# A change to a kernel

A Trainium2 kernel in raw Bass. Each change is traced through the code before it is run; then its result is given, and at the end why.

## The inputs

From the reference program:

~~~python
D_MODEL = 1024
BATCH = 1
SEQ = 1024
DEPTH = 1
D_CONV = D_MODEL // 2
D_ATTN = D_MODEL - D_CONV
D_MIX = D_CONV + D_ATTN
HEAD_DIM = 64
N_HEADS = D_ATTN // HEAD_DIM
CONV_GROUPS = D_CONV // HEAD_DIM
CONV_WIDTH = 3
ROPE_DIM = HEAD_DIM // 4
ROPE_THETA = 500000.0
N_IDX_HEADS = 8
IDX_DIM = 64
TOPK_MAX = 256
Q_BLOCK = 128
EPS = 1e-6
kernel_name = "hybrid_conv_dsa_parallel_heads"
SPLIT_SIZES = [D_CONV, D_CONV, D_CONV, D_CONV,
               D_ATTN, D_ATTN, D_ATTN, D_ATTN,
               N_IDX_HEADS * IDX_DIM, IDX_DIM, N_IDX_HEADS]
D_IN = sum(SPLIT_SIZES)
_drawn_inputs = setup_inputs
def setup_inputs(seed: int = 0) -> dict:
    key = jax.random.key(seed)
    ks = jax.random.split(key, 14)
    f32 = jnp.float32
    x = jax.random.normal(ks[0], (BATCH, SEQ, D_MODEL), f32)
    c = jax.random.normal(ks[1], (BATCH, D_MODEL), f32)
    offsets = jax.random.randint(ks[2], (BATCH, 1), 0, 1024, dtype=jnp.int32)
    positions = (jnp.arange(SEQ, dtype=jnp.int32)[None, :] + offsets).astype(jnp.int32)
    w_ada = jax.random.normal(ks[3], (D_MODEL, 3 * D_MODEL), f32) * (0.5 * D_MODEL ** -0.5)
    b_ada = jax.random.normal(ks[4], (3 * D_MODEL,), f32) * 0.1
    norm_in = 1.0 + 0.05 * jax.random.normal(ks[5], (D_MODEL,), f32)
    w_in = jax.random.normal(ks[6], (D_MODEL, D_IN), f32) * (D_MODEL ** -0.5)
    conv_w = jax.random.normal(ks[7], (CONV_WIDTH, D_CONV), f32) * (CONV_WIDTH ** -0.5)
    conv_b = jax.random.normal(ks[8], (D_CONV,), f32) * 0.02
    gn_conv = 1.0 + 0.05 * jax.random.normal(ks[9], (D_CONV,), f32)
    gn_attn = 1.0 + 0.05 * jax.random.normal(ks[10], (D_ATTN,), f32)
    w_out = jax.random.normal(ks[11], (D_MIX, D_MODEL), f32) * (D_MIX ** -0.5)
    norm_f = 1.0 + 0.05 * jax.random.normal(ks[12], (D_MODEL,), f32)
    return {"x": x, "c": c, "positions": positions, "w_ada": w_ada, "b_ada": b_ada,
            "norm_in": norm_in, "w_in": w_in, "conv_w": conv_w, "conv_b": conv_b,
            "gn_conv": gn_conv, "gn_attn": gn_attn, "w_out": w_out, "norm_f": norm_f}
def setup_inputs(seed=0):
    import zlib
    import numpy as np
    out = dict(_drawn_inputs(seed))
    spreads = {}
    factors = {'conv_b': 8.0, 'gn_conv': 7.071, 'gn_attn': 7.071}
    for name, (base, spread) in spreads.items():
        noise = np.random.default_rng([zlib.crc32(name.encode()), seed]).standard_normal(out[name].shape)
        drawn = base * np.exp(spread * noise) if base else spread * noise
        out[name] = __import__('jax').numpy.asarray(drawn.astype(out[name].dtype))
    for name, factor in factors.items():
        out[name] = (out[name] * factor).astype(out[name].dtype)
    return out
~~~

## The kernel

This version passes the check below. Parts that the changes do not touch are left out, as marked.

~~~python
from contextlib import ExitStack
import numpy as np
import concourse.bass as bass
from concourse import mybir
P = 128
D = 1024
S = 1024
KT = D // P
NB = S // P
HD = 64
NH = 8
NIH = 8
NT = 4
ROPE = 16
TOPK = 256
ROUND = 8
HALF = 512
EPS = 1e-6
IDX_SCALE = float(HD) ** -0.5 * float(NIH) ** -0.5
ATT_SCALE = float(HD) ** -0.5
TAKEN = -3.0e38
FUTURE = -3.3e38
BIG = 1.0e30
MAGIC = 1.5 * 2.0 ** 23
PI = 3.1415925
# ... lines 26 to 29 left out
ALU = mybir.AluOpType
ACT = mybir.ActivationFunctionType
V_C, V_NORM, V_BSH, V_BSC = 0, 8, 16, 24
V_CW, V_CB, V_GC, V_GA = 32, 44, 48, 52
V_FREQ, V_SIGN, V_EPS, V_COLS = 56, 57, 58, 64
def two_pi_parts():
    left, parts = 2 * np.pi, []
    for _ in range(3):
        m, e = np.frexp(left)
        parts.append(float(np.round(m * 256) / 256 * 2.0 ** e))
        left -= parts[-1]
    return parts + [float(left)]
UNITS = ([("ik", 0)] + [("iq", t) for t in range(NT)] + [("aq", 0), ("ak", 0)]
         + [("aq", t) for t in range(1, NT)] + [("ak", t) for t in range(1, NT)] + [("av", t) for t in range(NT)]
         + [(s, t) for t in range(NT) for s in ("cc", "cu", "cb", "cz")] + [("az", t) for t in range(NT)])
NU = len(UNITS)
UNIT = {u: n for n, u in enumerate(UNITS)}
STARTS = {s: 512 * i for i, s in enumerate(("cb", "cc", "cu", "cz", "aq", "ak", "av", "az", "iq"))}
NRAW = 2
def schedule():
    after = {
        ("iq", 0): [("iwt", 0)],
        ("ak", 0): [("idx", 2)],
        ("aq", 1): [("idx", 3)],
        ("aq", 2): [("idx", 4)],
        ("aq", 3): [("idx", 5)],
# ... lines 56 to 73 left out
SCHEDULE = schedule()
TURNED = [u for u in UNITS if u[0] in ("iq", "aq", "ak")]
TURN_AT = {u: m for m, u in enumerate(TURNED)}
NR = HD - ROPE
IQ0 = TOPK
HIGHS = {}
for _u in TURNED:
    HIGHS.setdefault(UNITS[UNIT[_u] + 1] if _u[1] == 0 else _u, []).append(TURN_AT[_u])
SPILLS = {}
for _u in TURNED:
    SPILLS.setdefault(UNIT[_u] + (3 if _u[1] == 0 else 2), []).append(TURN_AT[_u])
def pieces(t):
    out, j = [], P * (t - 1)
    while j < P * t:
        h, d = divmod(j, NR)
        n = min(NR - d, P * t - j)
        out.append((h, ROPE + d, j - P * (t - 1), n))
        j += n
    return out
def spilled(m):
    return 16 * sum(4 if TURNED[x][1] == 0 else 2 * len(pieces(TURNED[x][1])) for x in range(m % 2, m + 1, 2))
SCORES_IN = {UNIT[u]: (i, 1, 4 if i == 2 else 0)
             for i, u in enumerate((("aq", 1), ("aq", 2), ("aq", 3), ("ak", 1), ("ak", 2), ("ak", 3)), 2)}
GATE_IN = {UNIT[u]: kt for kt, u in zip(range(0, KT, 2), (("cz", 2), ("cc", 3), ("cu", 3), ("cb", 3)))}
H_DVE = (1, 4, 6)
X_GROUPS = ((0, 4), (4, 6), (6, 7), (7, 8))
IDX_BLOCKS = range(TOPK // P, NB)
NI = len(IDX_BLOCKS)
HALVINGS = 10
NPH = 3
PV_LAG = 2
STEPS = 12
LOGITS_AT = (4, 11, 13, 16, 18, 21, 23, 26)
MAX_AT = (6, 11, 14, 16, 17, 22, 23, 25)
EXP_AT = (10, 14, 17, 17, 22, 24, 27, 30)
FIRST_LOGITS = {2: 0, 3: 1, 4: 2, 5: 3, 6: 4, 10: 5, 12: 6, 14: 7}
TMP_AT, OUT_AT = 4, 5
LAST = 2 * STEPS * (NH - 1)
DSQ_AT = {24 * (2 * t + 1) + (9 if t < NT - 1 else 7): t for t in range(NT)}
DENS_AT = {24 * (2 * t + 1) + (11 if t < NT - 1 else 9): t for t in range(NT)}
KEEP_AT = {24 * (2 * t + 1) + (13 if t < NT - 1 else 11): t for t in range(NT)}
SUMS_AT = {24 * (2 * t + 2) + 11 + 4 * half: (t, half) for t in range(NT - 1) for half in range(2)}
SUMS_AT[LAST + 17] = (NT - 1, 0)
GATE_AT = {24 * (2 * t + 2) + 12: t for t in range(NT - 1)}
ADD_AT = {24 * (2 * t + 2) + 13 + 4 * half: (t, half) for t in range(NT - 1) for half in range(2)}
ADD_AT[LAST + 19] = (NT - 1, 0)
OUT_HIGH_AT = {24 * (2 + ct) + 15: ct for ct in range(4)}
OUT_HIGH_AT.update({LAST + x: 4 + n for n, x in enumerate((13, 16, 20, 22))})
OUT_LOW_AT = {LAST + x: 4 + n for n, x in enumerate((15, 18, 22))}
EARLY_PARTS = {4: 2, 5: 2, 6: 2, 7: 3, 8: 3, 10: 2, 11: 2}
def places(at):
    out = {}
    for h in range(1, NH):
        for i, x in enumerate(at):
            out.setdefault(2 * STEPS * (h - 1) + x, []).append(NB * h + i)
    return out
LOGITS = places(LOGITS_AT)
MAXES = places(MAX_AT)
EXPS = places(EXP_AT)
Y_SLOTS = 4
Y_ORDER = [(b, 0) for b in range(4)] + [(b, 1) for b in range(4)] + [(b, part) for b in range(4, NB) for part in range(2)]
Y_AT = {y: n for n, y in enumerate(Y_ORDER)}
def build(nc, a):
    with ExitStack() as ctx:
        base = 16512
        used = [0]
        def at(name, shape, dt, kb):
            off = base + int(kb * 1024)
            assert off % 32 == 0
            return nc.alloc_sbuf_tensor_at(name, shape, dt, offset=off)
        def sem(name):
            return ctx.enter_context(nc.semaphore(name))
        arena = ctx.enter_context(nc.sbuf_tensor("arena", [P, 207 * 256], F32))
# ... lines 147 to 185 left out
        T = [at(f"T{i}", [P, S], F32, kb) for i, kb in enumerate((153, 157))]
# ... lines 187 to 199 left out
        VV = at("VV", [P, NB, NH, 2 * HD], F32R, 113)
        vfull = at("vfull", [P, NB, NH, 2 * HD], F32, 113)
        vst = at("vst", [P, 2, S], F32, 145)
        convc = at("convc", [P, S], F32, 145)
# ... lines 204 to 218 left out
        phL = at("phL", [P, 2, HALF], F32R, 86)
        tmp = at("tmp", [P, HALF], F32, 76)
        nmx = at("nmx", [P, NB * NH], F32, 111.75)
        den = at("den", [P, NT, 2, NB], F32, 112.75)
        dsq = at("dsq", [P, 2, NB], F32, 112)
        dden = at("dden", [P, S], F32, 106)
        dT = at("dT", [16, P], F32, 188.5)
        ya = at("ya", [P, NT, S], F32, 16)
        woB = [at(f"woB{i}", [P, 2, D], F32R, kb) for i, kb in enumerate((145, 113))]
        ysq = [at(f"ysq{i}", [P, HALF], F32, kb) for i, kb in enumerate((90, 205))]
# ... lines 229 to 238 left out
        ps = ctx.enter_context(nc.psum_tensor("ps", [P, 8, HALF], F32))
        def two(b):
            return ps[:, b:b + 2, :].rearrange("p b n -> p (b n)")
        diq = nc.dram_tensor("turned_iq", [2, NIH, ROPE, S - IQ0], F32).ap()
        dgate = nc.dram_tensor("gate_row", [D], F32).ap()
        dd = nc.dram_tensor("den_rows", [NT, 16, P], F32).ap()
        dqk = nc.dram_tensor("qk_halves", [2, 2, NH, HD, S], F32).ap()
# ... lines 246 to 275 left out
        s_tmp = sem("s_tmp"); s_o = sem("s_o")
        s_dsq = sem("s_dsq"); s_dt = sem("s_dt"); s_dc = sem("s_dc"); s_dout = sem("s_dout"); s_din = sem("s_din")
        s_ysq = sem("s_ysq"); s_yss = sem("s_yss"); s_yln = sem("s_yln"); s_yrs = sem("s_yrs")
# ... lines 279 to 290 left out
        def score_of(i):
            o = (i * (i + 1) // 2 - 3) * P
            return score[:, o:o + (i + 1) * P]
        def bias_of(i):
            o = (i * (i + 1) // 2) * P
            return bias[:, o:o + (i + 1) * P]
        def rows(h):
            return slice(HD * (h % 2), HD * (h % 2) + HD)
        def chunks(sb):
            return [(j, max(0, j - 4 * sb)) for j in range(4 * sb + 4)]
        CH = [(h, sb, j, c) for h in range(NH) for sb in range(2) for j, c in chunks(sb)]
        CH_AT = {u[:3]: n for n, u in enumerate(CH)}
        def last_chunk(g):
            return CH_AT[(g // 2, g % 2, 4 * (g % 2) + 3)]
        TMPS = {2 * last_chunk(g) + 2 + TMP_AT: g for g in range(2 * NH - 1)}
        OUTS = {2 * last_chunk(g) + 2 + OUT_AT: g for g in range(2 * NH - 1)}
        def prob_of(sb, b):
            return prob[sb][b][:]
        def logit_bank(u):
            n = (u % NB + 1) * P
            if u < 4:
                return ps[:, 4 + u, 0:n]
            return two((2, 4, 6, 2)[u - 4] if u < NB else 2 - 2 * (u % 2))[:, 0:n]
        def wo_high(ct):
            return hH[:, ct, :] if ct < 4 else woB[ct // 2 - 2][:, ct % 2, :]
        def sums_bank(t, half):
            if t < NT - 1:
                return (3, 1)[half]
            return (1, 7)[half]
        def out_pair(b):
            return (2, 0, 4, 6)[b % 4]
        def cols_of(m):
            return slice(IQ0, S) if TURNED[m][0] == "iq" else slice(0, S)
        def turned_low(engine, waits, m, done):
            waits.wait_ge(s_splH, m + 1)
            c = cols_of(m)
            engine.tensor_tensor(hlL[m % 2][:, c], T[m % 2][:, c], hlH[m % 2][:, c].bitcast(F32), ALU.subtract).then_inc(done, 1)
        def wait_low(waits, m):
            if m < NT:
                waits.wait_ge(s_splL, m + 1)
            else:
                waits.wait_ge(s_splP, m + 1 - NT)
        def wait_h(waits, kt):
            if kt in H_DVE:
                waits.wait_ge(s_hD, H_DVE.index(kt) + 1)
            else:
                waits.wait_ge(s_hA, kt + 1 - sum(x < kt for x in H_DVE))
        block = ctx.enter_context(nc.Block())
        @block.sync
        def _(sp):
# ... lines 341 to 343 left out
            def load(n):
                if NRAW <= n < NU + NRAW:
                    sp.wait_ge(s_wL, n - NRAW + 1)
                if n == 0:
                    sp.dma_start(raw[:, 0, :, :], a["w_ik"]).then_inc(s_raw[0], 16)
                else:
                    sp.dma_start(raw[:, n % NRAW, :, :], a["w_units"][n - 1]).then_inc(s_raw[n % NRAW], 16)
# ... lines 351 to 363 left out
            def load_gate(kt):
                if kt >= 2:
                    sp.wait_ge(s_gacc, kt - 1)
                sp.dma_start(gw[:, kt % 2, :], w_ada[kt, :, 2 * D:3 * D]).then_inc(s_gw[kt % 2], 16)
            def spill(m):
# ... lines 369 to 371 left out
                for half, src in enumerate((hlH[m % 2][:].bitcast(F32), hlL[m % 2][:].bitcast(F32))):
                    if t == 0:
                        for g in range(2):
# ... lines 375 to 377 left out
                            else:
                                dst = dqk[("aq", "ak").index(sec), half, :, 8 * g:8 * g + 8, :]
                            sp.dma_start(dst, rows).then_inc(s_spill[m % 2], 16)
                    else:
                        for h, d, row, k in pieces(t):
# ... lines 383 to 385 left out
                            else:
                                dst = dqk[("aq", "ak").index(sec), half, h, d:d + k, :]
                            sp.dma_start(dst, rows).then_inc(s_spill[m % 2], 16)
            for kind, n in SCHEDULE:
                if kind != "unit":
# ... lines 391 to 419 left out
            def spread_den(t):
                sp.wait_ge(s_dc, t + 1)
                sp.dma_start(dd[t], dT[:]).then_inc(s_dout, 16)
                sp.wait_ge(s_dout, 16 * (t + 1))
                if t:
                    sp.wait_ge(s_add, 2 * t)
                for e in range(2):
                    sp.dma_start(dden[HD * e:HD * e + HD, :],
                                 dd[t, NB * e:NB * e + NB, :].rearrange("(o b) n -> o (b n)", o=1).broadcast_to([HD, S])).then_inc(s_din, 16)
            for h in range(NH):
# ... lines 430 to 441 left out
                if h >= 3 and h % 2:
                    spread_den((h - 3) // 2)
            sp.wait_ge(s_tp, last_chunk(2 * NH - 2) + 1)
            sp.dma_start(normf[:], a["norm_f"].rearrange("(o n) -> o n", o=1).broadcast_to([P, D])).then_inc(s_nf, 16)
            spread_den(NT - 1)
            sp.wait_ge(s_tp, len(CH))
            sp.wait_ge(s_o, 2 * NH)
            for b in range(2):
                sp.dma_start(xe[:, b, :], a["x"][0, P * b:P * b + P, :]).then_inc(s_xe[b], 16)
# ... lines 451 to 465 left out
        def _(pe):
# ... lines 467 to 473 left out
            def turn_x(kt, t):
                return pe.transpose(two(2 + 2 * (kt % 3))[:, P * t:P * t + P], xin[:, t, P * kt:P * kt + P], identF[:])
# ... lines 476 to 486 left out
            def unit(n):
# ... lines 488 to 496 left out
                for half in range(2):
                    out = ps[:, 2 * (n % 2) + half, 0:w]
                    cols = slice(S - w * (2 - half), S - w * (1 - half))
                    for kt in range(KT):
                        if n == 0 and half == 0:
                            pe.wait_ge(s_hH, kt + 1)
                            pe.wait_ge(s_hL, kt + 1)
                        pe.matmul(out, wH[:, n % 2, kt, :], hH[:, kt, cols], start=(kt == 0), stop=False)
                        pe.matmul(out, wH[:, n % 2, kt, :], hL[:, kt, cols], start=False, stop=False)
                        mm = pe.matmul(out, wL[:, n % 2, kt, :], hH[:, kt, cols], start=False, stop=(kt == KT - 1))
                        if n == NU - 1 and KT * half + kt in FIRST_LOGITS:
                            logits(FIRST_LOGITS[KT * half + kt])
                        at_step = KT * half + kt + 1
                        while b and at_step > first and scored * (2 * KT - first) < blocks * NIH * (at_step - first):
                            index_scores(b + scored // NIH, scored % NIH)
                            scored += 1
                mm.then_inc(s_unit, 1)
            def logits(u):
# ... lines 515 to 527 left out
                elif u > NB:
                    pe.wait_ge(s_exp, u - 1)
                    if u == NB + 1:
                        pe.wait_ge(s_evac, NU)
                if h >= 2 and h % 2 == 0 and i == 5:
                    pe.wait_ge(s_dc, h // 2)
                if h >= 3 and h % 2 == 1 and i in (4, 5):
                    pe.wait_ge(s_add, h - 3 + i - 3)
                dst = logit_bank(u)
# ... lines 537 to 560 left out
            for kind, n in SCHEDULE:
                if kind == "unit":
                    unit(n)
                elif kind == "iwt":
                    pe.wait_ge(s_evac, 1)
                    for b in range(NB):
                        mm = pe.transpose(ps[:, 4, NIH * b:NIH * b + NIH], Tik[32:40, P * b:P * b + P], identF[32:40, 32:40])
                    mm.then_inc(s_iwt, 1)
                elif kind == "gate":
                    pe.wait_ge(s_gacc, KT)
                    for half in range(2):
                        mm = pe.matmul(ps[0:1, 6 + half, :], onesF[:], gacc[:, HALF * half:HALF * half + HALF], start=True, stop=True)
                    mm.then_inc(s_gp, 1)
                elif kind == "most":
                    if n == 0:
                        pe.wait_ge(s_need, 1)
                        pe.wait_ge(s_v, NT)
                        pe.transpose(ps[0:NI, 6, 0:P], need, identF[:]).then_inc(s_mt, 1)
                    else:
                        pe.wait_ge(s_mc, 1)
                        pe.transpose(ps[0:1, 6, P:P + NI], count[0:NI, 0:1], identF[0:NI, 0:NI]).then_inc(s_mt, 1)
                elif kind == "vt":
                    pe.wait_ge(s_evac, UNIT[("av", n)] + 1)
# ... lines 584 to 589 left out
                    mm.then_inc(s_vt, 1)
                elif kind == "cn":
                    pe.wait_ge(s_sqH, n + 1)
                    pe.wait_ge(s_sqL, n + 1)
                    if n == 0:
                        pe.wait_ge(s_v, NT)
                        pe.wait_ge(s_pair, 1)
                    else:
                        pe.wait_ge(s_cvd, n)
                    for half in range(2):
                        cols = slice(HALF * half, HALF * half + HALF)
                        pe.matmul(ps[:, 4 + half, :], pairsR[:], sqH[:, cols], start=True, stop=False)
                        mm = pe.matmul(ps[:, 4 + half, :], pairsR[:], sqL[:, cols], start=False, stop=True)
                    mm.then_inc(s_cvp, 1)
            def turn(k):
                h, sb, j, c = CH[k]
                if j == 0:
                    pe.wait_ge(s_exp, NB * h + 4 * sb + 4 if k else NB)
                if k >= 2:
                    pe.wait_ge(s_pl, k - 1)
                for b in range(c, 4):
                    mm = pe.transpose(ps[:, 4 + k % 2, P * b:P * b + P], prob_of(sb, b)[:, P * j:P * j + P], identF[:])
                mm.then_inc(s_tp, 1)
            def values(k):
                h, sb, j, c = CH[k]
                g = 2 * h + sb
                pe.wait_ge(s_pl, k + 1)
                if k == 0:
                    pe.wait_ge(s_vv, NT)
                if j == 0 and g >= 2:
                    pe.wait_ge(s_o, g - 1)
                out = ps[:, 6 + sb, P * c:HALF]
                pe.matmul(out, VV[:, j, h, :], phH[:, k % NPH, P * c:HALF], start=(j == 0), stop=False, skip_group_check=True)
                pe.matmul(out, VV[:, j, h, :], phL[:, k % 2, P * c:HALF], start=False, stop=(j == 4 * sb + 3),
                          skip_group_check=True).then_inc(s_pv, 1)
            def denominators(t):
                pe.wait_ge(s_dsq, t + 1)
                pe.transpose(ps[0:16, 1, 0:P], dsq[:].rearrange("p e b -> p (e b)"), identF[:]).then_inc(s_dt, 1)
            def group_sums(t, half):
                pe.wait_ge(s_ysq, 2 * t + half + 1)
                if t < NT - 1:
                    pe.wait_ge(s_exp, NB * (2 * t + 2) + 7 + half)
                elif half == 0:
                    pe.wait_ge(s_dc, NT)
                else:
                    pe.wait_ge(s_o, 2 * NH)
                pe.matmul(ps[:, sums_bank(t, half), :], pairs[:], ysq[half][:], start=True, stop=True).then_inc(s_yss, 1)
            def out_step(b, part, half, ct):
                n = Y_AT[(b, part)]
                if half == 0 and ct == NT * part:
                    pe.wait_ge(s_yH, n + 1)
                    pe.wait_ge(s_yL, n + 1)
                if part == 0 and ct == 0:
                    if b >= 4:
                        pe.wait_ge(s_og, b - 3)
                    elif b == 0:
                        pe.wait_ge(s_exp, NB * NH - 1)
                    elif b == 1:
                        pe.wait_ge(s_exp, NB * NH)
                        if half:
                            pe.wait_ge(s_add, 2 * NT - 1)
                    elif b == 2:
                        pe.wait_ge(s_pl, len(CH))
                    elif half == 0:
                        pe.wait_ge(s_o, 2 * NH - 1)
                    else:
                        pe.wait_ge(s_add, 2 * NT)
                if b == 0 and half == 0:
                    pe.wait_ge(s_woH, ct + 1)
                    if ct < NT:
                        pe.wait_ge(s_woL, ct + 1)
                    else:
                        pe.wait_ge(s_woLd, ct - NT + 1)
                out = ps[:, out_pair(b) + half, :]
                cols = slice(HALF * half, HALF * half + HALF)
                pe.matmul(out, yH[b % 4][:, ct, :], wo_high(ct)[:, cols], start=(ct == 0), stop=False)
                pe.matmul(out, yH[b % 4][:, ct, :], hL[:, ct, cols], start=False, stop=False)
                mm = pe.matmul(out, yL[b % 4][:, ct, :], wo_high(ct)[:, cols], start=False, stop=(ct == KT - 1))
                if half == 1 and ct == KT - 1:
                    mm.then_inc(s_op, 1)
                elif b == NB - 1 and ct == KT - 1:
                    mm.then_inc(s_oph, 1)
            def out_part(b, part):
                for half in range(2):
                    for ct in range(NT * part, NT * part + NT):
                        out_step(b, part, half, ct)
# ... lines 676 to 703 left out
        def _(act):
            A = nc.scalar.activation
            act.wait_ge(s_const, 16 * 3)
            A(csilu, vec[:, V_C:V_C + KT], ACT.Silu).then_inc(s_csilu, 1)
            A(pairsR[:], pairs[:], ACT.Copy).then_inc(s_pair, 1)
            def split_high(n):
                act.wait_ge(s_raw[n % NRAW], 16 * (n // NRAW + 1))
                if n >= 2:
                    act.wait_ge(s_unit, n - 1)
                m = P
                A(wH[:, n % 2, :, 0:m], raw[:, n % NRAW, :, 0:m], ACT.Copy).then_inc(s_wH, 1)
            split_high(0)
            def square(t):
                act.wait_ge(s_x[t], 16)
                if t >= 4:
                    act.wait_ge(s_sumsq, t - 3)
                A(squares[:, t % 4, :], xin[:, t, :], ACT.Square, accum_out=sumsq[:, t:t + 1]).then_inc(s_sumsq, 1)
# ... lines 721 to 726 left out
            for kt in range(KT):
# ... lines 728 to 731 left out
                wait_h(act, kt)
                A(hH[:, kt, :], xT[:, kt, :], ACT.Copy).then_inc(s_hH, 1)
            split_high(1)
            def evacuate(n):
# ... lines 736 to 738 left out
                if sec == "ik":
                    A(Tik[:], src, ACT.Copy)
                    A(swapk[0:HD, :], src[HD:P, :], ACT.Copy)
                    A(swapk[HD:P, :], src[0:HD, :], ACT.Copy).then_inc(s_evac, 1)
                elif UNITS[n] in TURN_AT:
                    m = TURN_AT[UNITS[n]]
# ... lines 745 to 751 left out
                    if t == 0:
                        if sec != "iq":
                            act.wait_ge(s_rot, 2 if sec == "aq" else 3)
                        for g in range(2):
                            out = swap[HD * g:HD * g + HD, cols_of(m)]
                            if sec == "iq":
                                out = out.rearrange("p (b n) -> p b n", b=2)
                            mm = A(out, halves[HD - HD * g:P - HD * g], ACT.Copy)
                    mm.then_inc(s_evac, 1)
                elif sec == "av":
                    if t == 0:
                        act.wait_ge(s_idx, NIH * len(IDX_BLOCKS))
                    if t >= 2:
                        act.wait_ge(s_vt, t - 1)
                    A(vst[:, t % 2, :], src, ACT.Copy).then_inc(s_evac, 1)
                elif sec == "cc":
                    if t == 0:
                        act.wait_ge(s_vt, 3)
                    else:
                        act.wait_ge(s_cvs, t)
                    A(convc[:], src, ACT.Copy).then_inc(s_evac, 1)
                elif sec == "cu":
                    if t == 0:
                        act.wait_ge(s_vt, NT)
                    A(convu[:], src, ACT.Copy).then_inc(s_evac, 1)
                elif sec == "cb":
                    if t == 0:
                        wait_low(act, len(TURNED) - 1)
                    else:
                        act.wait_ge(s_cvn, t)
                    A(convb[:], src, ACT.Copy).then_inc(s_evac, 1)
                elif sec == "cz":
                    if t == 0:
# ... lines 785 to 787 left out
                elif sec == "az":
                    if t == 1:
                        act.wait_ge(s_gout, 16)
                    if t == 2:
                        act.wait_ge(s_gp, 1)
                    A(azs[:, t, :], src, ACT.Silu if t < NT - 1 else ACT.Copy).then_inc(s_evac, 1)
            def turned_high(m):
                if TURNED[m][1] == 0:
                    act.wait_ge(s_rot, 2 + ("iq", "aq", "ak").index(TURNED[m][0]))
                else:
                    act.wait_ge(s_evac, UNIT[TURNED[m]] + 1)
                if m >= 2:
                    act.wait_ge(s_spill[m % 2], spilled(m - 2))
                c = cols_of(m)
                A(hlH[m % 2][:, c], T[m % 2][:, c], ACT.Copy).then_inc(s_splH, 1)
            def taps(t):
                act.wait_ge(s_cvs, t + 1)
                A(conv0[:], convs[:, 2:2 + S], ACT.Identity, bias=vec[:, V_CB + t:V_CB + t + 1],
                  scale=vec[:, V_CW + 8 + t:V_CW + 9 + t]).then_inc(s_cvt, 1)
                A(conv1[:], convs[:, 1:1 + S], ACT.Copy, scale=vec[:, V_CW + 4 + t:V_CW + 5 + t]).then_inc(s_cvt, 1)
                act.wait_ge(s_cvy, 2 * t + 1)
                A(conv1[:], convs[:, 0:S], ACT.Copy, scale=vec[:, V_CW + t:V_CW + 1 + t]).then_inc(s_cvt, 1)
            def weights(u):
                h, i = u // NB, u % NB
                sb = i // 4
                act.wait_ge(s_mx, u + 1)
                if u == 5:
                    act.wait_ge(s_wL, NU)
                if h:
                    act.wait_ge(s_tp, CH_AT[(h - 1, sb, i)] + 1)
                A(prob_of(sb, i % 4), logit_bank(u), ACT.Exp, bias=nmx[:, u:u + 1], scale=-1.0,
                  accum_out=den[:, h // 2, h % 2, i:i + 1]).then_inc(s_exp, 1)
            evacuate(0)
# ... lines 821 to 826 left out
            for kind, n in SCHEDULE[1:]:
                if kind == "unit":
# ... lines 829 to 835 left out
                    if UNITS[n] == ("iq", 0):
                        act.wait_ge(s_rot, 1)
                        A(kiH[:], Tik[:], ACT.Copy).then_inc(s_kiH, 1)
                    for m in HIGHS.get(UNITS[n], ()):
                        turned_high(m)
# ... lines 841 to 843 left out
                    if sec == "cz":
                        act.wait_ge(s_cvy, 2 * t + 2)
                        A(conv0[:], convb[:], ACT.Square).then_inc(s_cvq, 1)
                        act.wait_ge(s_cvq, t + 1)
                        A(sqH[:], conv0[:], ACT.Copy).then_inc(s_sqH, 1)
                elif kind == "idx":
                    for h in range(NIH):
                        u = NIH * (n - 2) + h
                        act.wait_ge(s_idx, u + 1)
                        if u >= 2:
                            act.wait_ge(s_score, u - 1)
                        w = (n + 1) * P
                        A(relu[:, u % 2, 0:w], two(4 + 2 * (u % 2))[:, 0:w], ACT.Relu, scale=wabs[:, n, h:h + 1]).then_inc(s_relu, 1)
                elif kind == "vt":
                    act.wait_ge(s_vt, n + 1)
                    src = two(4 + 2 * (n % 2)).rearrange("p (b g d) -> p b g d", b=NB, g=2)
                    for g in range(2):
                        A(VV[:, :, 2 * n + g, HD * g:HD * g + HD], src[:, :, g, :], ACT.Copy).then_inc(s_vh, 1)
                    for g in range(2):
                        mm = A(vfull[:, :, 2 * n + g, HD - HD * g:2 * HD - HD * g], src[:, :, g, :], ACT.Copy)
                    mm.then_inc(s_v, 1)
                elif kind == "cn":
                    act.wait_ge(s_cvp, n + 1)
                    A(conv1[:], two(4), ACT.Ln, scale=1.0 / HD, bias=vec[:, V_EPS:V_EPS + 1]).then_inc(s_cvd, 1)
                    act.wait_ge(s_cvd, n + 1)
                    A(conv1[:], conv1[:], ACT.Exp, scale=-0.5).then_inc(s_cvr, 1)
            def split_prob(k):
                h, sb, j, c = CH[k]
                act.wait_ge(s_tp, k + 1)
                if k >= NPH:
                    act.wait_ge(s_pv, k - NPH + 1)
                A(phH[:, k % NPH, P * c:HALF], ps[:, 4 + k % 2, P * c:HALF], ACT.Copy).then_inc(s_ph, 1)
            def other_half(g):
                h, sb = g // 2, g % 2
                r, d = rows(h), rows(h + 1)
                act.wait_ge(s_pv, last_chunk(g) + 1)
                if g >= 1:
                    act.wait_ge(s_o, g)
                A(tmp[r, :], ps[d, 6 + sb, :], ACT.Copy).then_inc(s_tmp, 1)
            def pair_cols(t, half):
                return azs[:, t, :] if half is None else azs[:, t, HALF * half:HALF * half + HALF]
            def pair_log(t, half=None):
                act.wait_ge(s_add, 2 * t + (half if half is not None else 1) + 1)
                z = pair_cols(t, half)
                A(z, z, ACT.Ln, scale=1.0 / HD).then_inc(s_yln, 1)
            def pair_root(t, half=None):
                act.wait_ge(s_yln, t + (half or 0) + 1)
                z = pair_cols(t, half)
                A(z, z, ACT.Exp, scale=-0.5).then_inc(s_yrs, 1)
            def out_high(ct):
                act.wait_ge(s_wo, 16 * KT)
                if ct == 4:
                    act.wait_ge(s_lg, NB * NH)
                if ct == 6:
                    act.wait_ge(s_pv, CH_AT[(NH - 1, 1, 1)] + 1)
                A(wo_high(ct), wo[:, ct, :], ACT.Copy).then_inc(s_woH, 1)
            def high(b, part):
                if b >= Y_SLOTS and part == 0:
                    act.wait_ge(s_op, b - Y_SLOTS + 1)
                elif part == 0 and b < 2:
                    act.wait_ge(s_lg, NB * NH)
                elif part == 0:
                    act.wait_ge(s_pv, CH_AT[(NH - 1, 1, 2 * b - 1)] + 1)
                if part:
                    act.wait_ge(s_ya, NT if b < 4 else NT + 1)
                A(yH[b % Y_SLOTS][:, NT * part:NT * part + NT, :], (yconv, ya)[part][:, :, P * b:P * b + P], ACT.Copy).then_inc(s_yH, 1)
            for k in range(len(CH)):
                for x in (2 * k, 2 * k + 1):
                    if x % 2:
# ... lines 913 to 937 left out
            high(3, 0)
            other_half(2 * NH - 1)
            for t in range(NT - 1):
                pair_root(t)
# ... lines 942 to 946 left out
            def last_block():
                for half in range(2):
                    act.wait_ge(s_resh, half + 1)
                    cols = slice(HALF * half, HALF * half + HALF)
                    A(xe[:, 1, cols], te[:, 1, cols], ACT.Square, accum_out=finh[:, half:half + 1]).then_inc(s_fsq, 1)
                act.wait_ge(s_fv, NB)
                A(finr[:, NB - 1:NB], fin[:, NB - 1:NB], ACT.Sqrt, scale=1.0 / D, bias=vec[:, V_EPS:V_EPS + 1]).then_inc(s_fs, 1)
                act.wait_ge(s_fr, 1)
                act.wait_ge(s_rnh, 2)
                A(oe[:, 1, HALF:D], oe[:, 1, HALF:D], ACT.Copy, scale=finr[:, NB - 1:NB]).then_inc(s_finh[1], 1)
            for b in range(NB):
                if b + 4 < NB:
# ... lines 959 to 970 left out
        def _(dve):
            v = nc.vector
            chain = [0]
            def link(ins):
                chain[0] += 1
                ins.then_inc(own_dve, 1)
                dve.wait_ge(own_dve, chain[0])
# ... lines 978 to 981 left out
            def ada_sum(kt):
                dve.wait_ge(s_wa[kt % 4], 16 * (kt // 4 + 1))
                if kt == 0:
                    v.tensor_scalar(acc[:], wa[0][:], csilu[:, 0:1], None, ALU.mult).then_inc(s_acc, 1)
                else:
                    dve.wait_ge(s_acc, kt)
                    v.scalar_tensor_tensor(acc[:], wa[kt % 4][:], csilu[:, kt:kt + 1], acc[:], ALU.mult, ALU.add).then_inc(s_acc, 1)
            for kt in range(KT):
                ada_sum(kt)
            def normalize(n):
                lo_t, hi_t = X_GROUPS[n]
                dve.wait_ge(s_std, n + 1)
                link(v.reciprocal(rstd[:, lo_t:hi_t], rstd[:, lo_t:hi_t]))
                for t in range(lo_t, hi_t):
                    v.tensor_scalar(xin[:, t, :], xin[:, t, :], rstd[:, t:t + 1], None, ALU.mult).then_inc(s_xn, 1)
            normalize(0)
            dve.wait_ge(s_modp, 1)
            v.tensor_tensor(shift, ps[:, 0, 0:KT], vec[:, V_BSH:V_BSH + KT], ALU.add)
            link(v.tensor_tensor(amp, ps[:, 0, KT:2 * KT], vec[:, V_BSC:V_BSC + KT], ALU.add))
            v.scalar_tensor_tensor(amp, amp, 1.0, vec[:, V_NORM:V_NORM + KT], ALU.add, ALU.mult).then_inc(s_amp, 1)
            for n in range(1, len(X_GROUPS)):
                normalize(n)
            dve.wait_ge(s_amp, 1)
            def make_h(kt):
                dve.wait_ge(s_xtp, kt + 1)
                v.tensor_scalar(xT[:, kt, :], two(2 + 2 * (kt % 3)), amp[:, kt:kt + 1], shift[:, kt:kt + 1],
                                ALU.mult, ALU.add).then_inc(s_hD, 1)
# ... lines 1009 to 1027 left out
            def rotate(m):
                sec = TURNED[m][0]
                c = cols_of(m)
                dve.wait_ge(s_evac, UNIT[TURNED[m]] + 1)
                v.tensor_tensor(T[m % 2][:, c], T[m % 2][:, c], tabC[:, c], ALU.mult)
                link(v.tensor_tensor(swap[:, c], swap[:, c], tabS[:, c], ALU.mult))
                v.tensor_tensor(T[m % 2][:, c], T[m % 2][:, c], swap[:, c], ALU.add).then_inc(s_rot, 1)
# ... lines 1035 to 1096 left out
            def take_above():
# ... lines 1098 to 1107 left out
                dve.wait_ge(s_mt, 1)
                v.tensor_reduce(count[0:NI, 0:1], ps[0:NI, 6, 0:P], mybir.AxisListType.X, ALU.max).then_inc(s_mc, 1)
                dve.wait_ge(s_mt, 2)
                top = most[0:1, :]
                link(v.tensor_scalar(top, ps[0:1, 6, P:P + NI], 1.0 / ROUND, 0.5 - 0.5 / ROUND, ALU.mult, ALU.add))
                link(v.tensor_scalar(top, top, MAGIC, None, ALU.add))
                link(v.tensor_scalar(top, top, MAGIC, None, ALU.subtract))
# ... lines 1115 to 1137 left out
            def gate_sum(kt):
                dve.wait_ge(s_gw[kt % 2], 16 * (kt // 2 + 1))
                if kt == 0:
                    v.tensor_scalar(gacc[:], gw[:, 0, :], csilu[:, 0:1], None, ALU.mult).then_inc(s_gacc, 1)
                else:
                    dve.wait_ge(s_gacc, kt)
                    v.scalar_tensor_tensor(gacc[:], gw[:, kt % 2, :], csilu[:, kt:kt + 1], gacc[:], ALU.mult, ALU.add).then_inc(s_gacc, 1)
# ... lines 1145 to 1147 left out
            dve.wait_ge(s_bg, 16)
            v.tensor_tensor(grow[:], ps[0:1, 6:8, :].rearrange("p b n -> p (b n)"), grow[:], ALU.add).then_inc(s_grow, 1)
            dve.wait_ge(s_mask, len(IDX_BLOCKS))
            dve.wait_ge(s_vones, 3)
            def row_max(u):
                i = u % NB
                dve.wait_ge(s_lg, u + 1)
                src = logit_bank(u)
                v.tensor_tensor_reduce(src, src, bias_of(i), -ATT_SCALE, 3.0e38, ALU.add, ALU.min, nmx[:, u:u + 1]).then_inc(s_mx, 1)
            def low_prob(k):
                h, sb, j, c = CH[k]
                dve.wait_ge(s_ph, k + 1)
                if k >= 2:
                    dve.wait_ge(s_pv, k - 1)
                v.tensor_tensor(phL[:, k % 2, P * c:HALF], ps[:, 4 + k % 2, P * c:HALF],
                                phH[:, k % NPH, P * c:HALF].bitcast(F32), ALU.subtract).then_inc(s_pl, 1)
            def head_out(g):
                h, sb = g // 2, g % 2
                r = rows(h)
                dve.wait_ge(s_tmp, g + 1)
                v.tensor_tensor(ya[r, h // 2, HALF * sb:HALF * sb + HALF], ps[r, 6 + sb, :], tmp[r, :], ALU.add).then_inc(s_o, 1)
            def square_den(t):
                dve.wait_ge(s_exp, 2 * NB * (t + 1))
                if t:
                    dve.wait_ge(s_dt, t)
                v.tensor_tensor(dsq[:], den[:, t, :, :], den[:, t, :, :], ALU.mult).then_inc(s_dsq, 1)
            def keep_den(t):
                dve.wait_ge(s_dt, t + 1)
                if t:
                    dve.wait_ge(s_dout, 16 * t)
                v.tensor_scalar(dT[:], ps[0:16, 1, 0:P], HD * EPS, None, ALU.mult).then_inc(s_dc, 1)
            def pair_gate(t, half=None):
                dve.wait_ge(s_ysq, 2 * t + (half if half is not None else 1) + 1)
                if t == NT - 1:
                    dve.wait_ge(s_az, 1)
                cols = slice(0, S) if half is None else slice(HALF * half, HALF * half + HALF)
                v.scalar_tensor_tensor(ya[:, t, cols], ya[:, t, cols], vec[:, V_GA + t:V_GA + t + 1], azs[:, t, cols],
                                       ALU.mult, ALU.mult).then_inc(s_yg, 1)
            def pair_add(t, half):
                dve.wait_ge(s_yss, 2 * t + half + 1)
                dve.wait_ge(s_din, 32 * (t + 1))
                dve.wait_ge(s_yg, t + (half if t == NT - 1 else 0) + 1)
                cols = slice(HALF * half, HALF * half + HALF)
                v.tensor_tensor(azs[:, t, cols], ps[:, sums_bank(t, half), :], dden[:, cols], ALU.add).then_inc(s_add, 1)
            def pair_scale(t, half=None):
                n = t + (half or 0)
                dve.wait_ge(s_yrs, n + 1)
                dve.wait_ge(s_yg, n + 1)
                cols = slice(0, S) if half is None else slice(HALF * half, HALF * half + HALF)
                v.tensor_tensor(ya[:, t, cols], ya[:, t, cols], azs[:, t, cols], ALU.mult).then_inc(s_ya, 1)
            def low_out(ct):
                dve.wait_ge(s_woH, ct + 1)
                v.tensor_tensor(hL[:, ct, :], wo[:, ct, :], wo_high(ct).bitcast(F32), ALU.subtract).then_inc(s_woLd, 1)
            def low_y(b, part):
                dve.wait_ge(s_yH, Y_AT[(b, part)] + 1)
                k = slice(NT * part, NT * part + NT)
                v.tensor_tensor(yL[b % Y_SLOTS][:, k, :], (yconv, ya)[part][:, :, P * b:P * b + P],
                                yH[b % Y_SLOTS][:, k, :].bitcast(F32), ALU.subtract).then_inc(s_yL, 1)
            for u in range(NB):
                row_max(u)
            for k in range(len(CH)):
                for x in (2 * k, 2 * k + 1):
                    if x % 2:
                        low_prob(k)
                    for u in MAXES.get(x, ()):
                        row_max(u)
                    if x in OUTS:
                        head_out(OUTS[x])
                    if x in DSQ_AT:
                        square_den(DSQ_AT[x])
                    if x in KEEP_AT:
                        keep_den(KEEP_AT[x])
                    if x in GATE_AT:
                        pair_gate(GATE_AT[x])
                    if x == LAST + 17:
                        pair_gate(NT - 1, 0)
                    if x in ADD_AT:
                        pair_add(*ADD_AT[x])
                    if x in OUT_LOW_AT:
                        low_out(OUT_LOW_AT[x])
                if k == LAST // 2 + 3:
                    low_y(0, 0)
                if k == LAST // 2 + 5:
                    low_y(1, 0)
                if k == LAST // 2 + 11:
                    low_y(2, 0)
            head_out(2 * NH - 1)
            low_y(3, 0)
            pair_gate(NT - 1, 1)
            for t in range(NT - 1):
                pair_scale(t)
            pair_scale(NT - 1, 0)
            pair_add(NT - 1, 1)
            low_out(7)
            for b in range(4):
                low_y(b, 1)
            pair_scale(NT - 1, 1)
# ... lines 1245 to 1267 left out
            for half in range(2):
# ... lines 1269 to 1271 left out
                else:
                    dve.wait_ge(s_oph, 1)
                v.tensor_tensor(te[:, 1, cols], ps[:, out_pair(b) + half, :], gate[:, cols], ALU.mult).then_inc(s_teh, 1)
                dve.wait_ge(s_teh, half + 1)
                v.tensor_tensor(te[:, 1, cols], te[:, 1, cols], xe[:, 1, cols], ALU.add).then_inc(s_resh, 1)
# ... lines 1277 to 1288 left out
        def _(pool):
            g = nc.gpsimd
            def split_low(n):
                pool.wait_ge(s_wH, n + 1)
                g.tensor_tensor(wL[:, n % 2, :, :], raw[:, n % NRAW, :, :], wH[:, n % 2, :, :].bitcast(F32),
                                ALU.subtract).then_inc(s_wL, 1)
            split_low(0)
            split_low(1)
            for kind, n in SCHEDULE:
                if kind == "unit":
                    sec, t = UNITS[n]
                    if sec != "cb" and n + 2 < NU:
                        split_low(n + 2)
                    for m in HIGHS.get(UNITS[n], ()):
                        if m >= NT:
                            turned_low(g, pool, m, s_splP)
                    if sec == "cb":
                        pool.wait_ge(s_evac, UNIT[("cu", t)] + 1)
                        if t == 0:
                            wait_low(pool, len(TURNED) - 1)
                            g.memset(convs[:, 0:2], 0.0).then_inc(s_pad, 1)
                        g.tensor_tensor(convs[:, 2:2 + S], convc[:], convu[:], ALU.mult).then_inc(s_cvs, 1)
                        split_low(n + 2)
                        pool.wait_ge(s_cvt, 3 * t + 2)
                        g.tensor_tensor(conv0[:], conv0[:], conv1[:], ALU.add).then_inc(s_cvy, 1)
                        pool.wait_ge(s_cvt, 3 * t + 3)
                        pool.wait_ge(s_cvy, 2 * t + 1)
                        g.tensor_tensor(conv0[:], conv0[:], conv1[:], ALU.add).then_inc(own_pool, 1)
                        pool.wait_ge(own_pool, 3 * t + 1)
                        pool.wait_ge(s_evac, n + 1)
                        g.tensor_tensor(convb[:], convb[:], conv0[:], ALU.mult).then_inc(s_cvy, 1)
                    if sec == "cz":
                        pool.wait_ge(s_sqH, t + 1)
                        g.tensor_tensor(sqL[:], conv0[:], sqH[:].bitcast(F32), ALU.subtract).then_inc(s_sqL, 1)
                elif kind == "idx":
                    pool.wait_ge(s_score, NIH * (n - 1))
                    pool.wait_ge(s_range, 2 * (n - 1))
                    d = score_of(n)[:, P * n:P * n + P]
                    g.affine_select(out=d, in_=d, compare_op=ALU.is_ge, fill=FUTURE, base=0, pattern=[[-1, P]],
                                    channel_multiplier=1).then_inc(s_caus, 1)
                elif kind == "cn":
                    pool.wait_ge(s_cvr, n + 1)
                    pool.wait_ge(s_cvy, 2 * n + 2)
                    g.tensor_tensor(convb[:], convb[:], conv1[:], ALU.mult).then_inc(own_pool, 1)
                    pool.wait_ge(own_pool, 3 * n + 2)
                    g.tensor_scalar(convb[:], convb[:], vec[:, V_GC + n:V_GC + n + 1], None, ALU.mult).then_inc(own_pool, 1)
                    pool.wait_ge(own_pool, 3 * n + 3)
                    pool.wait_ge(s_evac, UNIT[("cz", n)] + 1)
                    g.tensor_tensor(yconv[:, n, :], yconv[:, n, :], convb[:], ALU.mult).then_inc(s_cvn, 1)
                if (kind, n) == ("unit", 5):
                    g.memset(bias[:, 0:3 * P], 0.0).then_inc(s_vones, 1)
                    pool.wait_ge(s_vones, 1)
                    for i in range(2):
                        d = bias_of(i)[:, P * i:P * i + P]
                        g.affine_select(out=d, in_=d, compare_op=ALU.is_ge, fill=-BIG, base=0, pattern=[[-1, P]],
                                        channel_multiplier=1).then_inc(s_vones, 1)
                if kind == "vt":
                    for e in range(2):
                        pool.wait_ge(s_vh, 2 * n + e + 1)
                        pool.wait_ge(s_v, n + 1)
                        o = HD - HD * e
                        mm = g.tensor_tensor(VV[:, :, 2 * n + e, o:o + HD], vfull[:, :, 2 * n + e, o:o + HD],
                                             VV[:, :, 2 * n + e, HD - o:2 * HD - o].bitcast(F32), ALU.subtract)
                    mm.then_inc(s_vv, 1)
            def pair_square(t, half):
                pool.wait_ge(s_o, 4 * t + half + 3)
                if t:
                    pool.wait_ge(s_yss, 2 * t + half - 1)
                z = ya[:, t, HALF * half:HALF * half + HALF]
                g.tensor_tensor(ysq[half][:], z, z, ALU.mult).then_inc(s_ysq, 1)
            def out_low(ct):
                pool.wait_ge(s_woH, ct + 1)
                g.tensor_tensor(hL[:, ct, :], wo[:, ct, :], wo_high(ct).bitcast(F32), ALU.subtract).then_inc(s_woL, 1)
            pair_square(0, 0)
            pair_square(0, 1)
            out_low(0)
            pair_square(1, 0)
            out_low(1)
            pair_square(1, 1)
            out_low(2)
            pair_square(2, 0)
            out_low(3)
            pair_square(2, 1)
            pair_square(NT - 1, 0)
            pair_square(NT - 1, 1)
INPUTS = ("x", "positions", "w_ada", "w_out", "norm_f", "b_gate", "w_ik", "w_units", "vecs", "ident_f",
          "pairs")
def kernel(x, c, positions, w_ada, b_ada, norm_in, w_in, conv_w, conv_b, gn_conv, gn_attn, w_out, norm_f):
    import concourse.bacc as bacc
    from concourse.bass_utils import run_bass_kernel_spmd
    def columns(v):
        return np.asarray(v).reshape(-1, P).T
    w_in = np.asarray(w_in)
    head = np.arange(NH)[:, None] * HD
    first = np.concatenate([(head + r + np.arange(8)).reshape(-1) for r in (0, 8)])
    rest = (head + ROPE + np.arange(NR)).reshape(-1)
    turned = np.concatenate([first, rest])
    plain = np.arange(NH * HD)
    tiles = np.stack([w_in[:, STARTS[s] + (turned if (s, t) in TURN_AT else plain)[P * t:P * t + P]] for s, t in UNITS[1:]])
    w_ik = np.zeros((D, P), np.float32)
    w_ik[:, 0:8] = w_in[:, 4608:4616]
    w_ik[:, HD:HD + 56] = w_in[:, 4616:4672]
    w_ik[:, 32:40] = w_in[:, 4672:4680]
    freq = np.float32(500000.0) ** (-np.arange(ROPE // 2, dtype=np.float32) / np.float32(ROPE // 2))
    row = np.arange(P) % ROPE
    vecs = np.zeros((P, V_COLS), np.float32)
    for at, v in ((V_C, c), (V_NORM, norm_in), (V_BSH, b_ada[:D]), (V_BSC, b_ada[D:2 * D]), (V_CW, conv_w),
                  (V_CB, conv_b), (V_GC, gn_conv), (V_GA, gn_attn)):
        v = columns(v)
        vecs[:, at:at + v.shape[1]] = v
    vecs[:, V_FREQ] = freq[row % (ROPE // 2)]
    vecs[:, V_SIGN] = np.where(np.arange(P) < HD, -1.0, 1.0)
    vecs[:, V_EPS] = EPS
    group = np.arange(P) // HD
    arrays = {
        "x": x, "positions": positions, "w_ada": w_ada, "w_out": w_out, "norm_f": norm_f, "b_gate": b_ada[2 * D:],
        "w_ik": w_ik.reshape(KT, P, P).transpose(1, 0, 2),
        "w_units": tiles.reshape(NU - 1, KT, P, P).transpose(0, 2, 1, 3),
        "vecs": vecs, "ident_f": np.eye(P, dtype=np.float32),
        "pairs": (group[:, None] == group[None, :]).astype(np.float32),
    }
    arrays = {"in_" + k: np.ascontiguousarray(arrays[k]) for k in INPUTS}
    nc = bacc.Bacc("TRN2", target_bir_lowering=False, num_devices=1)
    aps = {k: nc.dram_tensor("in_" + k, arrays["in_" + k].shape, mybir.dt.from_np(arrays["in_" + k].dtype),
                             kind="ExternalInput").ap() for k in INPUTS}
    aps["out"] = nc.dram_tensor("out", (1, S, D), F32, kind="ExternalOutput").ap()
    build(nc, aps)
    return run_bass_kernel_spmd(nc, [arrays], core_ids=[0]).results[0]["out"]
~~~

## The check

Each version is built for the chip and then run in the instruction-level simulator with its race detector on. The run must end, and the outputs must be finite and agree with the reference within bounds. A version can fail by a data race, a semaphore race, a deadlock, NaN or inf, wrong values, a read of memory that it has not written, or a refusal by the build. The simulator fills memory that was never written with NaN and refuses most reads of bytes that still belong to an earlier tile. The race detector takes semaphore waits and drains, with what follows from them, as order. Queue order serves between TensorE's matmuls and transposes, except in the row-tile case below; on another engine it does not order a compute instruction's write after an earlier compute instruction's read, whatever the distance. It also counts as data races, when nothing orders them, two engines on one PSUM bank and 32-partition quadrant, reads included; two matmuls from different row tiles of one tiling mode into one bank and quadrant; and two Pool instructions in which different Q7 cores both read or both write the same 16 partitions, the cores being counted from each operand's start partition. A wait on an engine's compute instruction covers its earlier compute instructions. Most reads of SBUF or PSUM bytes last written under another tensor's name are refused, padding included.

## Change 1, to the kernel above

~~~diff
--- before.py
+++ after.py
@@ -108,6 +108,7 @@
 EXP_AT = (10, 14, 17, 17, 22, 24, 27, 30)
 FIRST_LOGITS = {2: 0, 3: 1, 4: 2, 5: 3, 6: 4, 10: 5, 12: 6, 14: 7}
 TMP_AT, OUT_AT = 4, 5
+ADDED = 2 * NH - 2
 LAST = 2 * STEPS * (NH - 1)
 DSQ_AT = {24 * (2 * t + 1) + (9 if t < NT - 1 else 7): t for t in range(NT)}
 DENS_AT = {24 * (2 * t + 1) + (11 if t < NT - 1 else 9): t for t in range(NT)}
@@ -617,7 +618,7 @@
                 if k == 0:
                     pe.wait_ge(s_vv, NT)
                 if j == 0 and g >= 2:
-                    pe.wait_ge(s_o, g - 1)
+                    pe.wait_ge(s_tmp, g - 1)
                 out = ps[:, 6 + sb, P * c:HALF]
                 pe.matmul(out, VV[:, j, h, :], phH[:, k % NPH, P * c:HALF], start=(j == 0), stop=False, skip_group_check=True)
                 pe.matmul(out, VV[:, j, h, :], phL[:, k % 2, P * c:HALF], start=False, stop=(j == 4 * sb + 3),
@@ -879,7 +880,10 @@
                 act.wait_ge(s_pv, last_chunk(g) + 1)
                 if g >= 1:
                     act.wait_ge(s_o, g)
-                A(tmp[r, :], ps[d, 6 + sb, :], ACT.Copy).then_inc(s_tmp, 1)
+                mm = A(tmp[r, :], ps[d, 6 + sb, :], ACT.Copy)
+                if g < ADDED:
+                    mm = A(ya[r, h // 2, HALF * sb:HALF * sb + HALF], ps[r, 6 + sb, :], ACT.Copy)
+                mm.then_inc(s_tmp, 1)
             def pair_cols(t, half):
                 return azs[:, t, :] if half is None else azs[:, t, HALF * half:HALF * half + HALF]
             def pair_log(t, half=None):
@@ -1211,7 +1215,7 @@
                         low_prob(k)
                     for u in MAXES.get(x, ()):
                         row_max(u)
-                    if x in OUTS:
+                    if x in OUTS and OUTS[x] >= ADDED:
                         head_out(OUTS[x])
                     if x in DSQ_AT:
                         square_den(DSQ_AT[x])
@@ -1359,18 +1363,31 @@
             def out_low(ct):
                 pool.wait_ge(s_woH, ct + 1)
                 g.tensor_tensor(hL[:, ct, :], wo[:, ct, :], wo_high(ct).bitcast(F32), ALU.subtract).then_inc(s_woL, 1)
-            pair_square(0, 0)
-            pair_square(0, 1)
-            out_low(0)
-            pair_square(1, 0)
-            out_low(1)
-            pair_square(1, 1)
-            out_low(2)
-            pair_square(2, 0)
-            out_low(3)
-            pair_square(2, 1)
-            pair_square(NT - 1, 0)
-            pair_square(NT - 1, 1)
+            def head_add(n):
+                h, sb = n // 2, n % 2
+                r = rows(h)
+                pool.wait_ge(s_tmp, n + 1)
+                z = ya[r, h // 2, HALF * sb:HALF * sb + HALF]
+                g.tensor_tensor(z, z, tmp[r, :], ALU.add).then_inc(s_o, 1)
+            for t in range(NT):
+                if t:
+                    pool.wait_ge(s_ysq, 2 * t)
+                head_add(4 * t)
+                if 1 <= t <= 2:
+                    pool.wait_ge(s_o, 4 * t + 1)
+                    out_low(2 * t - 2)
+                    pool.wait_ge(s_woL, 2 * t - 1)
+                head_add(4 * t + 1)
+                if t < NT - 1:
+                    head_add(4 * t + 2)
+                pair_square(t, 0)
+                if 1 <= t <= 2:
+                    out_low(2 * t - 1)
+                    pool.wait_ge(s_woL, 2 * t)
+                if t < NT - 1:
+                    pool.wait_ge(s_ysq, 2 * t + 1)
+                    head_add(4 * t + 3)
+                pair_square(t, 1)
 INPUTS = ("x", "positions", "w_ada", "w_out", "norm_f", "b_gate", "w_ik", "w_units", "vecs", "ident_f",
           "pairs")
 def kernel(x, c, positions, w_ada, b_ada, norm_in, w_in, conv_w, conv_b, gn_conv, gn_attn, w_out, norm_f):
~~~

### Trace

**Step 1. The hunks.**
- H1: new constant `ADDED = 2 * NH - 2` = 14.
- H2: in `values`, the wait at `j == 0 and g >= 2` moves from `s_o >= g-1` to `s_tmp >= g-1`; PSUM banks 6 and 7.
- H3: `other_half(g)` for g < 14 gains a second ACT copy, `ps[r, 6+sb]` to `ya[r, h//2, half]`; `s_tmp` moves to that second copy.
- H4: DVE `head_out` runs only for g = 14 (loop) and g = 15 (after the loop).
- H5: Pool gains `head_add(n)`, `ya += tmp`, incrementing `s_o`; the tail is re-sequenced with waits on `s_ysq`, `s_o`, `s_woL`.

**Step 2. Who increments `s_o`, in what order?**
Pool calls: t=0: 0,1,2,3; t=1: 4..7; t=2: 8..11; t=3: 12,13. That is 14 increments, and DVE adds g=14 and 15, total 16 = `2 * NH`. `head_out(14)` waits `s_tmp >= 15`, from `other_half(14)`, which waits `s_o >= 14`, the last Pool increment. `head_add(n)` waits `s_tmp >= n+1`, from `other_half(n)`, which waits `s_o >= n`. The increments form one chain, so value n+1 always means group n. `s_tmp` is ACT's alone, one per group. No semaphore race.

**Step 3. Banks 6/7 reuse (H2).**
For g ≤ 13 the only readers of bank `6+sb` are the two ACT copies, and `s_tmp` sits on the second; a wait on it covers the first. `values` for g=2 waits `s_tmp >= 1` (group 0, bank 6); g=9 waits 8 (group 7, bank 7); g=15 waits 14 (group 13, bank 7). All waited groups are below 14. DVE's reads for g=14, 15 are followed by `out_step` b=3 half 0 waiting `s_o >= 15`, and `group_sums(3,1)` into bank 7 waiting `s_o >= 16`. Closed. The new ACT read follows `s_pv >= last_chunk(g)+1`.

**Step 4. `tmp` and `ya` data.**
`other_half(g)` overwrites `tmp[r]` after `s_o >= g`, so after `head_add(g-1)` has read it. `head_add` reads `ya[r]` and `tmp[r]` after `s_tmp >= n+1`, both written under their own names. The sum is still `ps[r] + ps[d]` in fp32. Pool's operands are SBUF, both starting at partition 0 or both at 64; legal. ACT's first write to `ya` (g=0) comes earlier than DVE's did by one semaphore hop. DVE's earlier waits before its loop (`s_mask`, `s_vones`) no longer precede it directly. Does the chain still carry them? `row_max(0)` follows those waits on DVE, then `s_mx`, `weights`, `s_exp`, `turn`, `values`, `s_pv`. `other_half(0)` inherits them. `values(0)` also waits `s_pl`, covering earlier DVE instructions. The tensor earlier at 16 KiB is left out.

**Step 5. Pool core rule, head against head.**
For odd h, r = 64..127; counted from the operand start, core 0 serves partitions 64–79, whereas a 128-partition instruction serves them with core 4. For even h the cores match. Odd heads: n = 2,3 (h=1), 6,7, 10,11; n = 0,1,4,5,8,9,12,13 are even. Odd against odd uses equal cores, even against odd disjoint partitions, and step 2's chain orders all `head_add` anyway.

**Step 6. Odd `head_add` against full-width Pool instructions.**
The Trainium skill, "GPSIMD Engine Reference", states that consecutive Pool instructions are no barrier between Q7 cores, so each pair needs a wait.
- t=0: `head_add(2)` then `pair_square(0,0)`, which waits `s_o >= 4t+half+3` = 3, that is `head_add(2)` complete. Then `s_ysq >= 1`, `head_add(3)`, then `pair_square(0,1)` waits `s_o >= 4`. Ordered.
- Before `head_add(2)`: Pool's schedule-loop instructions. Are they ordered before it? `head_add(2)` waits `s_tmp >= 3`, which needs `s_o >= 2`, a wait on Pool's `head_add(1)`, covering all earlier Pool instructions.
- t=1: `s_ysq >= 2`, `head_add(4)`, `s_o >= 5`, `out_low(0)`, `s_woL >= 1`, `head_add(5)`, `head_add(6)`, `pair_square(1,0)` waits `s_o >= 7`; `out_low(1)`, `s_woL >= 2`, `s_ysq >= 3`, `head_add(7)`, `pair_square(1,1)` waits `s_o >= 8`. `out_low(1)` issues after the `s_o >= 7` wait, hence after `head_add(6)`.
- t=2: the same with 9, 3, 11, `s_woL >= 4`, `s_ysq >= 5`, 12.
- t=3: `s_ysq >= 6`, even heads 12, 13; `pair_square(3,0)` waits 15, `(3,1)` waits 16.
Every pair carries a wait.

**Step 7. Deadlock: do Pool's blocking waits delay a `head_add` that ACT needs?**
With 12 chunks per head, x = 24h + 2·chunk. `last_chunk` is 12h+3 (sb=0) and 12h+11 (sb=1). `TMPS` puts `other_half(2h)` at x = 24h+12 and `other_half(2h+1)` at 24h+28. So g=3 at 52, g=4 at 60, g=5 at 76, g=6 at 84, g=7 at 100, g=8 at 108, g=9 at 124, g=11 at 148, g=12 at 156, g=13 at 172, g=14 at 180 = LAST+12.
- `out_low(0)` waits `s_woH >= 1`: `OUT_HIGH_AT` 24·2+15 = 63, after `other_half(4)` at 60 and before `other_half(6)` at 84, which needs `head_add(5)`. `other_half(5)` at 76 needs only `head_add(4)`, before `out_low(0)`.
- `out_low(1)`: `out_high(1)` at 87; `other_half(7)` at 100 needs `head_add(6)`, earlier; `other_half(8)` needs `head_add(7)`, after `out_low(1)`, satisfied.
- `out_low(2)`: 111; `other_half(9)` at 124 needs `head_add(8)`, earlier. `out_low(3)`: 135, before `other_half(12)` at 156.
- `pair_square(1,0)` waits `s_yss >= 1`: `SUMS_AT` (0,0) at 59, needing `s_ysq >= 1`, available after g=2 at 36. `pair_square(1,1)` waits `s_yss >= 2`: (0,1) at 63, needing `pair_square(0,1)`, after g=3 at 52. t=2 needs 107 and 111; `group_sums(1,1)` needs `pair_square(1,1)`, after g=7 at 100. t=3 needs 155 and 159, after g=11 at 148.
- `group_sums(0,1)` waits `s_exp >= 24`, unchanged. DVE `pair_gate(0)` at 60 waits `s_ysq >= 2`, from 52. `pair_gate(1)` at 108 needs g=7 at 100.
- `head_add(0)` runs after Pool's schedule loop; `other_half(1)` at 28 needs it. Those Pool instructions depend on ACT's schedule loop, which precedes its chunk loop.
Each wait points to a lower x. The ACT and PE loop bodies are left out; PE's changed wait is met earlier than before.

**Step 8. Other users of `s_o` and removed waits.**
The dropped `head_out` calls take only `s_tmp >= g+1` off DVE. What on DVE leaned on it? `pair_gate` writes `ya` after `s_ysq`, which follows `s_o`. `low_prob`, `row_max`, `keep_den` carry their own waits. `most` and `gate` reads of banks 6/7 on DVE precede `low_prob(0)`, covered by `s_pl`. SP's `s_o >= 16` is still reached. PE lost knowledge of DVE progress through `s_o`; it regains more through `s_pl >= k+1` in the same `values`.

**Step 9. Weighing.**
No fault was found in the printed lines. The riskiest new access is the 64-partition `head_add` at partition 64 beside full-width Pool instructions, closed by `pool.wait_ge(s_ysq, 2 * t + 1)`, `pool.wait_ge(s_woL, 2 * t)` and `pool.wait_ge(s_o, 4 * t + half + 3)`. The version is expected to pass.

Verdict before the run: it passes the check (chance of passing: 82 in 100).

### Result

The version passed the check. It also gave the right result on a Trainium2 chip.

## Why change 1 passed

A near version failed with a data race:

~~~text
RaceCondition: Serialization hazard (Pool instruction with Q7 core 4 reading SBUF partitions 64-79 then Pool instruction with Q7 core 0 reading SBUF partitions 64-79): the earlier instruction is Pool instruction #104 and engine Pool is only synchronized with Pool instructions through #103 when the current instruction issues; two Q7 cores both reading, or both writing, the same 16 SBUF partitions at the same time can corrupt data and hang the Pool engine (seen on trn2 hardware). Make the Pool engine wait for the earlier instruction's completion before it issues the current one.
Earlier instruction:
[cut]
~~~

From that version to this one:

~~~diff
--- before.py
+++ after.py
@@ -1371,7 +1371,11 @@
                 g.tensor_tensor(z, z, tmp[r, :], ALU.add).then_inc(s_o, 1)
             for t in range(NT):
+                if t:
+                    pool.wait_ge(s_ysq, 2 * t)
                 head_add(4 * t)
                 if 1 <= t <= 2:
+                    pool.wait_ge(s_o, 4 * t + 1)
                     out_low(2 * t - 2)
+                    pool.wait_ge(s_woL, 2 * t - 1)
                 head_add(4 * t + 1)
                 if t < NT - 1:
@@ -1380,5 +1384,7 @@
                 if 1 <= t <= 2:
                     out_low(2 * t - 1)
+                    pool.wait_ge(s_woL, 2 * t)
                 if t < NT - 1:
+                    pool.wait_ge(s_ysq, 2 * t + 1)
                     head_add(4 * t + 3)
                 pair_square(t, 1)
~~~

The new `head_add` works on 64 partitions. By the check's rule, Q7 cores are counted from each operand's start partition, and two cores may not both read, or both write, the same 16 partitions unordered. For odd heads `rows(h)` is 64..127, so core 0 serves partitions 64-79; the full-width `pair_square` and `out_low` serve them with core 4.

The message has core 4 first, core 0 second: a full-width instruction, then an odd-head add. It does not name the pair. In the near version the first such pair in program order is `pair_square(0, 0)` then `head_add(3)`, likely the one reported. The only wait between them was `s_tmp >= 4`, which leads through `other_half(3)` and `s_o >= 3` to `head_add(2)`, the Pool instruction just before the square. That fits "#104" against "through #103".

This version closes it with `pool.wait_ge(s_ysq, 2 * t + 1)`, 1 at t=0, a wait on that square. At t=1 and 2 the values 3 and 5 guard `head_add(7)` and `head_add(11)`, and `pool.wait_ge(s_woL, 2 * t)` (2, 4) covers the `out_low` issued after the square. The opposite order is closed by `s_o >= 4 * t + half + 3`. The Trainium skill, "GPSIMD Engine Reference", states that consecutive Pool instructions are no barrier between cores. The near version on a chip: not run.

The trace in hindsight. Steps 5 and 6 decided it: they counted cores from the operand's start partition and named `s_ysq >= 2t+1`, one of the five waits the near version lacked, and the one that orders that pair.

Step 3 holds: `out_step` b=3 half 0 into bank 6 waits `s_o >= 15`, and `group_sums(3,1)` into bank 7 waits `s_o >= 16`. Recounts of steps 2, 6 and 7 (14 + 2 = 16 increments; `other_half` at 24h+12 and 24h+28; `out_high` at 63, 87, 111, 135) agree.

Step 4 rested on the left-out earlier tenant of 16 KiB, step 7 on the left-out ACT and PE loop bodies. The pass settles both: no race, no refused read, no deadlock.

To carry over. When work on a partition range that does not start at 0 is moved onto Pool, count the Q7 cores from each operand's start partition. Check that every full-width Pool instruction before or after it is ordered by a wait or an explicit drain that covers the earlier of the two, not only the one before it.
